# A change to a kernel

A Trainium2 kernel in raw Bass. Each change is traced through the code before it is run; then its result is given, and at the end why.

## The inputs

From the reference program:

~~~python
D_MODEL = 1024
BATCH = 1
SEQ = 256
DEPTH = 2
GRID_W = 64
N_MIXERS = 2
NORM_EPS = 1e-6
ROPE_THETA = 10000.0
RET_HEADS = 4
RET_DK = 256
RET_DV = 512
RET_QK = RET_HEADS * RET_DK
RET_V = RET_HEADS * RET_DV
RET_CHUNK = 128
ATT_HEADS = 8
ATT_KV_HEADS = 2
ATT_HD = 128
ATT_GROUP = ATT_HEADS // ATT_KV_HEADS
ATT_Q = ATT_HEADS * ATT_HD
ATT_KV = ATT_KV_HEADS * ATT_HD
Q_BLOCK = 128
D_FF = 2816
N_EXPERTS = 8
TOP_K = 2
D_FF_EXPERT = 3584
kernel_name = 'hybrid_retention_gqa_moe_adaln_encoder'
_drawn_inputs = setup_inputs
def setup_inputs(seed: int = 0) -> dict:
    key = jax.random.key(seed)
    ks = iter(jax.random.split(key, 40))
    D = D_MODEL
    def nrm(shape, scale):
        return jax.random.normal(next(ks), shape, jnp.float32) * scale
    def gain(n):
        return 1.0 + nrm((n,), 0.02)
    a = 5.0 + jnp.arange(RET_HEADS, dtype=jnp.float32)
    base_logit = jnp.log(2.0 ** a - 1.0)
    inp = {}
    inp['x'] = nrm((BATCH, SEQ, D), 1.0)
    inp['c'] = nrm((BATCH, D), 1.0)
    inp['l0_ada_w'] = nrm((D, 6 * D), 0.5 * D ** -0.5)
    inp['l0_ada_b'] = nrm((6 * D,), 0.01)
    inp['l0_norm1_g'] = gain(D)
    inp['l0_norm2_g'] = gain(D)
    inp['l0_ret_w_in'] = nrm((D, 2 * RET_QK + 2 * RET_V), D ** -0.5)
    inp['l0_ret_decay_logit'] = base_logit[None, :] + nrm((2, RET_HEADS), 0.01)
    inp['l0_ret_gn_g'] = gain(RET_V)
    inp['l0_ret_w_out'] = nrm((RET_V, D), RET_V ** -0.5)
    inp['l0_ffn_w_gate'] = nrm((D, D_FF), D ** -0.5)
    inp['l0_ffn_w_up'] = nrm((D, D_FF), D ** -0.5)
    inp['l0_ffn_w_down'] = nrm((D_FF, D), D_FF ** -0.5)
    inp['l1_ada_w'] = nrm((D, 6 * D), 0.5 * D ** -0.5)
    inp['l1_ada_b'] = nrm((6 * D,), 0.01)
    inp['l1_norm1_g'] = gain(D)
    inp['l1_norm2_g'] = gain(D)
    inp['l1_attn_w_qkv'] = nrm((D, ATT_Q + 2 * ATT_KV), D ** -0.5)
    inp['l1_attn_q_norm_g'] = gain(ATT_HD)
    inp['l1_attn_k_norm_g'] = gain(ATT_HD)
    inp['l1_attn_w_out'] = nrm((ATT_Q, D), ATT_Q ** -0.5)
    inp['l1_moe_w_router'] = nrm((D, N_EXPERTS), D ** -0.5)
    inp['l1_moe_b_router'] = nrm((N_EXPERTS,), 0.01)
    inp['l1_moe_w_gate'] = nrm((N_EXPERTS, D, D_FF_EXPERT), D ** -0.5)
    inp['l1_moe_w_up'] = nrm((N_EXPERTS, D, D_FF_EXPERT), D ** -0.5)
    inp['l1_moe_w_down'] = nrm((N_EXPERTS, D_FF_EXPERT, D), D_FF_EXPERT ** -0.5)
    inp['final_ada_w'] = nrm((D, 2 * D), 0.5 * D ** -0.5)
    inp['final_ada_b'] = nrm((2 * D,), 0.01)
    inp['final_norm_g'] = gain(D)
    return inp
def setup_inputs(seed=0):
    import zlib
    import numpy as np
    out = dict(_drawn_inputs(seed))
    spreads = {}
    factors = {'l0_ada_b': 3.97,
     'l0_norm1_g': 5.802,
     'l0_norm2_g': 5.995,
     'l0_ret_gn_g': 6.686,
     'l1_ada_b': 4.733,
     'l1_norm1_g': 8.0,
     'l1_norm2_g': 18.632,
     'l1_attn_q_norm_g': 8.0,
     'l1_attn_k_norm_g': 8.0,
     'l1_moe_b_router': 29.209,
     'final_ada_b': 4.39,
     'final_norm_g': 7.756}
    for name, (base, spread) in spreads.items():
        noise = np.random.default_rng([zlib.crc32(name.encode()), seed]).standard_normal(out[name].shape)
        drawn = base * np.exp(spread * noise) if base else spread * noise
        out[name] = jnp.asarray(drawn.astype(out[name].dtype))
    for name, factor in factors.items():
        out[name] = (out[name] * factor).astype(out[name].dtype)
    return out
~~~

## The kernel

This version passes the check below. Parts that the changes do not touch are left out, as marked.

~~~python
from contextlib import ExitStack
import numpy as np
import concourse.bass as bass
from concourse import mybir
P = 128
D = 1024
SEQ = 256
TT = SEQ // P
KT = D // P
GRID_W = 64
RH, RDK, RDV = 4, 256, 512
RQK, RV = RH * RDK, RH * RDV
W_IN = 2 * RQK + 2 * RV
AH, AKV, AHD = 8, 2, 128
QKV = (AH + 2 * AKV) * AHD
FF = 2816
E = 8
# ... lines 18 to 27 left out
UW = 2048
RING = 6
HRING = 3
CB = 512
U_RET = 0
N_IN = W_IN // CB
U_ROUT = U_RET + 2 * N_IN
FCH = 256
N_FF = FF // FCH
OUT_ORDER = ((0, 0), (0, 1), (0, 2), (1, 0), (1, 1), (1, 2), (0, 3), (1, 3))
U_FF = U_ROUT + 2 * (RV // CB)
# ... lines 39 to 44 stand in the diff
ECH = 512
N_EC = FE // ECH
# ... lines 47 to 51 left out
AC = 512
AK = KT // 2
A_IN = 8
A_FIN = A_IN
A_L1 = A_FIN + 4
A_FF = A_L1
A_AT = A_FF + N_FF - 1
# ... lines 59 to 62 left out
C_EPS = C_ONE + P
# ... lines 64 to 80 left out
        for half in range(2):
# ... lines 82 to 97 left out
def encoder(nc, x, l0_ada_w, l0_ada_b, l0_norm2_g, l0_ret_w_in, l0_ret_decay_logit,
# ... lines 99 to 103 left out
    with ctx:
# ... lines 105 to 113 left out
        def sem(name):
            return ctx.enter_context(nc.semaphore(name))
        stage = sb("stage", [RING, UW])
        lo = at("lo", [RING, UW], 0, F32R)
        hi = sb("hi", [HRING, UW], F32R)
# ... lines 119 to 143 left out
        warm = sb("warm", [8])
# ... lines 145 to 180 left out
        oT_hi = at("oT_hi", [AH, SEQ], R, F32R)
        oT_lo = at("oT_lo", [AH, SEQ], R + 8 * KW, F32R)
        qkv = at("qkv", [TT, QKV], R + 16 * KW)
# ... lines 184 to 188 left out
        probT = at("probT", [2, TT, SEQ], R + 50 * KW)
# ... lines 190 to 192 left out
        qtab = at("qtab", [2, TT, AHD], R + 62 * KW)
# ... lines 194 to 233 left out
        bank = ctx.enter_context(nc.psum_tensor("bank", [P, 8, 512], F32))
# ... lines 235 to 241 left out
        eps = cst[:, C_EPS:C_EPS + 1]
        w_load = [sem(f"w_load{i}") for i in range(RING)]
# ... lines 244 to 249 stand in the diff
        p_step = sem("p_step")
        p_acc = sem("p_acc")
# ... lines 252 to 263 left out
        a_out = sem("a_out")
# ... lines 265 to 316 left out
        arope = sem("arope")
# ... lines 318 to 324 left out
        at_pT = sem("at_pT")
        at_o = sem("at_o")
        o_hi = sem("o_hi")
        o_lo = sem("o_lo")
# ... lines 329 to 387 left out
        w_in_v, w_out_v = rows(l0_ret_w_in), rows(l0_ret_w_out)
        fg_v, fu_v, fd_v = rows(l0_ffn_w_gate), rows(l0_ffn_w_up), rows(l0_ffn_w_down)
# ... lines 390 to 401 left out
        def _(sp):
# ... lines 403 to 408 left out
            sp.sem_inc(y_sent, 1)
            sp.sem_inc(scale_done, 1)
            sp.sem_inc(h_ready, TT)
            sp.sem_inc(tr_done, 4)
            sp.sem_inc(hT_hi_done, 4)
            sp.sem_inc(hT_done, 4)
            sp.sem_inc(g_tr, 1)
            def load(b, src, more=0):
                sp.wait_ge(w_used, b + more + 1)
                nk = src.shape[1]
                dst_ap = stage[:, b % RING, :].rearrange("p (k n) -> p k n", k=nk)
                for ks in (slice(0, nk // 2), slice(nk // 2, nk)):
                    sp.dma_start(dst_ap[:, ks, :], src[:, ks, :]).then_inc(w_load[b % RING], 16)
            def load_pair(b, k0, cols, more=0):
                sp.wait_ge(w_used, b + more + 1)
                dst_ap = stage[:, b % RING, :].rearrange("p (k g n) -> p k g n", k=4, g=2)
                for g, wv in enumerate((fg_v, fu_v)):
                    sp.dma_start(dst_ap[:, :, g, :], wv[:, k0:k0 + 4, cols]).then_inc(w_load[b % RING], 16)
            def load_ada(c, half, w, bias, col, more=0):
                sp.wait_ge(a_free[half], c + 1 + more)
                sp.dma_start(ada_w[:, half], rows(w)[:, AK * half:AK * half + AK, bass.ds(col, AC)]).then_inc(a_load[half], 16)
                if half == 0:
                    sp.dma_start(ada_b[0:1, :], bias.unsqueeze(0)[:, bass.ds(col, AC)]).then_inc(a_load[half], 16)
            def load_pre(half, k):
                src = rows(l0_ada_w)[:, k, 0:2 * D].rearrange("p (s n) -> p s n", s=2)
                sp.dma_start(pre_w[half][:, k], src[:, :, half * HALF:(half + 1) * HALF]).then_inc(pre_load[half * KT + k], 16)
            def load_in(u):
                cc, kg = in_unit(u)
                load(U_RET + u, w_in_v[:, 4 * kg:4 * kg + 4, cc * CB:(cc + 1) * CB])
            sp.dma_start(vecs[:, :, :], columns.rearrange("p (a k) -> p a k", k=KT)).then_inc(c_in, 16)
            xv = x.rearrange("a (t p) d -> p (a t) d", p=P)
            for t in range(TT):
                sp.dma_start(xs[:, t, :], xv[:, t, :]).then_inc(x_in[t], 16)
            load_pre(0, 0)
# ... lines 443 to 449 stand in the diff
                    load_pre(1, k)
                load_in(u)
            sp.dma_start(cst[:, C_TRI:C_N], consts[:, C_TRI:C_N]).then_inc(table_in, 16)
            sp.wait_ge(b_zero, 1)
            for u in range(4, 2 * N_IN):
                load_in(u)
# ... lines 456 to 474 left out
            load_pair(U_FF, 0, slice(0, FCH))
# ... lines 476 to 492 stand in the diff
                kg, n = k // 2, k % 2
                load(U_AOUT + k, ao_v[:, 4 * kg:4 * kg + 4, n * CB:(n + 1) * CB])
            def load_gate_up(e, b, col, more):
                for m, wv in ((0, mg_v), (2, mu_v)):
                    for g in range(2):
                        load(b + m + g, wv[e, :, 4 * g:4 * g + 4, col] if isinstance(e, int) else
                             wv[bass.ds(e, 1), :, 4 * g:4 * g + 4, col].rearrange("a p k n -> p (a k) n"), more)
# ... lines 500 to 517 left out
            sp.wait_ge(r_meta, 1)
# ... lines 519 to 525 left out
            last = sp.value_load(meta[0:1, bass.ds(passes - 1, 1)], min_val=0, max_val=E - 1)
# ... lines 527 to 644 left out
        def _(act):
# ... lines 646 to 650 left out
            def high(b, more=0, occ=0):
                act.wait_ge(w_load[b % RING], 32 * (b // RING + 1) + occ * 32)
                if b not in (U_FF + 1, U_QKV + 1):
                    act.wait_ge(w_used, RING + b - HRING + 1 + more)
                nc.scalar.copy(hi_of(b), stage[:, b % RING, :]).then_inc(hi_done, 1)
            def ada_take(c, dst_ap, more=0):
                act.wait_ge(a_sum, 2 + c + 1 + more)
                nc.scalar.copy(dst_ap, bank[:, 3, :]).then_inc(a_out, 1)
            def mod_at(col):
                return mods[:, :, :, :].rearrange("p a b d -> p (a b d)")[:, bass.ds(col, AC)]
# ... lines 661 to 682 left out
            for t in range(TT):
# ... lines 684 to 688 left out
                nc.scalar.activation(root[:, t:t + 1], ssq[:, t:t + 1], ACT.Sqrt, scale=1.0 / D, bias=eps).then_inc(root_done, 1)
            for t in range(TT):
                act.wait_ge(p_rstd, t + 1)
                nc.scalar.activation(xr[:, t, :], xs[:, t, :], ACT.Copy, scale=rstd[:, t:t + 1]).then_inc(xr_done, 1)
# ... lines 693 to 704 left out
            def take_chunk(cc):
                act.wait_ge(w_used, RING + U_RET + in_ends(cc) + 1)
# ... lines 707 to 713 left out
            def q_take(h):
# ... lines 715 to 717 left out
                nc.scalar.copy(rqk[h][:, 0], bank[:, 4 if h else 7, :].rearrange("p (k n) -> p k n", k=2)).then_inc(qT_done, 1)
            def k_take(h):
                act.wait_ge(qk_tr, 2 * h + 2)
                nc.scalar.copy(rqk[h][:, 1], bank[:, 5 if h else 0, :].rearrange("p (k n) -> p k n", k=2)).then_inc(kT_done, 1)
# ... lines 722 to 728 stand in the diff
            high_pre(1)
            for u in range(4, 2 * N_IN + 1):
                cc = u // 2 - 2 if u >= 10 else u - 6
                high(U_RET + u)
# ... lines 733 to 753 left out
            def g_roots(h):
                act.wait_ge(mv_done, h + 1)
                i = slice(2 * h, 2 * h + 2)
                nc.scalar.activation(groot[:, i], gmv[:, i, 1], ACT.Sqrt, bias=eps).then_inc(groot_done, 1)
            def y_take(h):
                act.wait_ge(y_done, 2 * h + 2)
                act.wait_ge(st_done, 2 * h + 2)
                for t in range(TT):
                    nc.scalar.copy(proj[:, 4 + h, t, :], bank[:, (7, 2)[t], :]).then_inc(yraw_done, 1)
# ... lines 763 to 788 left out
            def fin_take(a):
# ... lines 790 to 792 left out
                act.wait_ge(a_out, 1 + A_FIN + a + 1)
                act.dma_start(fin_dram[0:1, a * AC:(a + 1) * AC], finrow[0:1, :]).then_inc(row_out, 16)
# ... lines 795 to 814 left out
            def f_silu_step(cc):
                act.wait_ge(w_used, RING + U_FF + 2 if isinstance(cc, int) and cc == 0 else cc * 3 + (RING + U_FF + 1))
                act.wait_ge(f_act, cc)
                nc.scalar.activation(fsil[:, :, :], bank[:, 0:2, 0:FCH], ACT.Silu).then_inc(f_silu, 1)
            def f_high_act(cc, dst=faT_hi):
                act.wait_ge(f_tr, cc + 1)
                nc.scalar.copy(dst[:, :, :], bank[:, 2, :].rearrange("p (k n) -> p k n", k=2)).then_inc(f_hi, 1)
            def f_chunk(it, q, pair):
                b = U_FF + 2 + 3 * q
                cc = it * 2 + 1 + q
                high(b, it * 6, it)
# ... lines 826 to 837 stand in the diff
            high(U_QKV - 1)
            f_silu_step(N_FF - 1)
# ... lines 840 to 845 stand in the diff
            high_T(2, (1,))
            high(U_QKV + 2)
            def head_roots(i):
                act.wait_ge(hsum, i + 1)
                hd = slice(AH, AH + AKV) if i == 0 else slice(4 * i - 4, 4 * i)
                nc.scalar.activation(ahs[:, :, 1, hd], ahs[:, :, 0, hd], ACT.Sqrt, scale=1.0 / AHD, bias=eps).then_inc(hroot, 1)
            def aq_take(i):
                act.wait_ge(aq_tr, i + 1)
                dst_ap = akT[:, :, :] if i == 0 else aqT[:, 2 * i - 2:2 * i, :]
                nc.scalar.copy(dst_ap, bank[:, AQ_BANK[i], :].rearrange("p (k n) -> p k n", k=2)).then_inc(aq_out, 1)
            def soft(h):
                act.wait_ge(at_max, h + 1)
                if h >= 2:
                    act.wait_ge(at_tr, h - 1)
                for t in range(TT):
                    ins = nc.scalar.activation(prob[:, h % 2, t, :], bank[:, 4 + h % 2, t * SEQ:(t + 1) * SEQ], ACT.Exp,
                                               bias=asm[:, h, 1, t:t + 1], scale=ahs[:, t, 3, h:h + 1],
                                               accum_out=asm[:, h, 2, t:t + 1])
                    ins.then_inc(at_exp, 1)
            def pT_take(h):
                act.wait_ge(at_tr, h + 1)
                if h >= 2:
                    act.wait_ge(at_o, h - 1)
# ... lines 869 to 875 stand in the diff
                nc.scalar.copy(hi_o(k), stage[:, b % RING, :]).then_inc(hi_done, 1)
            def qkv_copy(i):
                n = QKV_ORDER[i]
                act.wait_ge(w_used, RING + U_QKV + 2 * i + 2)
                for t in range(TT):
                    nc.scalar.copy(qkv[:, t, n * CB:(n + 1) * CB], bank[:, QKV_BANK[i][t], :]).then_inc(qkv_out, 1)
            def qkv_squares(i):
                if i:
                    act.wait_ge(hsum, i)
                cols = AKV * AHD if i == 0 else 4 * AHD
                for t in range(TT):
                    nc.scalar.activation(asq[:, t, 0:cols], bank[:, QKV_BANK[i][t], 0:cols], ACT.Square).then_inc(sq_done, 1)
# ... lines 888 to 897 left out
            qkv_squares(1)
            aq_take(1)
            act.wait_ge(w_used, RING + U_QKV + 4)
            high_o(2)
            head_roots(1)
# ... lines 903 to 928 stand in the diff
                act.wait_ge(h_ready, 2 * 3 + t + 1)
                act.dma_start(h_dram[t * P:(t + 1) * P, :], hs[:, t, :]).then_inc(hrow_out, 16)
                nc.scalar.copy(hh[:, t, :], hs[:, t, :]).then_inc(hh_done, 1)
            def high_e(b, more=0, occ=0):
                act.wait_ge(w_load[b % RING], 32 * (b // RING + 1) + occ * 32)
                nc.scalar.copy(hi_e(b), stage[:, b % RING, :]).then_inc(hi_done, 1)
# ... lines 935 to 941 left out
            act.wait_ge(w_used, RING + U_AOUT + 4)
# ... lines 943 to 950 left out
            def take_gathered(w):
                act.wait_ge(gath, w * 2 + 1)
                nc.scalar.copy(hg_hi[:, :, :], bank[:, 6:8, :].rearrange("p b (k n) -> p (b k) n", k=4)).then_inc(hg_hi_done, 1)
            def take_rows(w):
                act.wait_ge(g_tr, w + 1)
                act.wait_ge(w_used, w * UNITS_ITEM + (RING + U_MOE - 4))
                nc.scalar.copy(hg_hi[:, :, :], bank[:, 6:8, :].rearrange("p b (k n) -> p (b k) n", k=4)).then_inc(hg_hi_done, 1)
            def take_index(w, first=False):
                act.wait_ge(put_tr, w + 1)
                if first:
                    nc.scalar.copy(ix[:, 0:24], bank[:, 3, 0:24]).then_inc(put_done, 1)
# ... lines 962 to 1049 left out
        def _(dve):
# ... lines 1051 to 1055 left out
            def low(b, more=0):
                dve.wait_ge(hi_done, b + 1 + more)
                nc.vector.tensor_tensor(lo[:, b % RING, :], stage[:, b % RING, :],
                                        hi_of(b).bitcast(F32), ALU.subtract).then_inc(lo_done, 1)
            def ada(c, half, more=0):
                dve.wait_ge(a_load[half], (32, 16)[half] * (c + 1) + more * (32, 16)[half])
                if half == 0:
                    dve.wait_ge(a_sum, c + 1 + more)
                acc = ada_acc[:, c % 2, :]
                for j in range(AK):
                    k = AK * half + j
                    ins = nc.vector.scalar_tensor_tensor(out=acc, in0=ada_w[:, half, j, :], scalar=cact[:, k:k + 1],
                                                         in1=acc if k else ada_b[:, :], op0=ALU.mult, op1=ALU.add)
                    if k < KT - 1:
                        ins.then_inc(a_step, 1)
                        dve.wait_ge(a_step, (KT - 1) * c + k + 1 + more * (KT - 1))
                    else:
                        ins.then_inc(a_acc, 1)
                        dve.wait_ge(a_acc, c + 1 + more)
                dve.sem_inc(a_free[half], 1)
            def scale(s, took):
                m = mods[:, s % 2]
                dve.wait_ge(g_in, 16 * s)
                if took:
                    dve.wait_ge(a_out, 1 + took)
                nc.vector.scalar_tensor_tensor(out=m[:, 1, :], in0=m[:, 1, :], scalar=1.0, in1=normg[:, :],
                                               op0=ALU.add, op1=ALU.mult).then_inc(scale_done, 1)
# ... lines 1083 to 1117 left out
            def pre(half, ks):
                acc = pre_sum(half)
                for k in ks:
                    dve.wait_ge(pre_load[half * KT + k], 16)
# ... lines 1122 to 1126 left out
                    if k < KT - 1:
                        ins.then_inc(p_step, 1)
                        dve.wait_ge(p_step, (KT - 1) * half + k + 1)
# ... lines 1130 to 1143 left out
            def low_pre(half, k):
                j = AK * half + k
                dve.wait_ge(h0_hi, j + 1)
                nc.vector.tensor_tensor(hT_lo[:, j, :], yT[:, k, :], hT_hi[:, j, :].bitcast(F32),
                                        ALU.subtract).then_inc(h0_done, 1)
            dve.wait_ge(c_act, 1)
            pre(0, range(0, 1))
            for t in range(TT):
                dve.wait_ge(root_done, t + 1)
# ... lines 1153 to 1162 stand in the diff
                full_pre(0, k)
                low_pre(0, k)
            low(U_RET + 1)
# ... lines 1166 to 1176 stand in the diff
                link(nc.vector.tensor_scalar(dec[:, h], dst[:, 0], decln[:, h:h + 1], None, ALU.mult))
                nc.vector.scalar_tensor_tensor(out=dec[:, h], in0=dst[:, 1], scalar=decln[:, RH + h:RH + h + 1],
                                               in1=dec[:, h], op0=ALU.mult, op1=ALU.add).then_inc(arg_done, 1)
            for u in range(6, 2 * N_IN):
                low(U_RET + u)
                if u < 8:
                    ada(0, u - 6)
# ... lines 1184 to 1190 left out
            def fin(i):
                ada(A_FIN + i // 2, i % 2)
# ... lines 1193 to 1281 left out
            for n in range(2):
                for t in range(TT):
                    if n and t == 0:
                        dve.wait_ge(t0_done, 1)
                    else:
                        dve.wait_ge(w_used, RING + U_FF + n - 1)
                    seam_residual(0, t, n, bank[:, 6 * n + t, :])
                    out_scale(t, n)
# ... lines 1290 to 1296 stand in the diff
                nc.vector.tensor_tensor(fact[:, :, :], bank[:, 0:2, FCH:2 * FCH], fsil[:, :, :], ALU.mult).then_inc(f_act, 1)
            def f_low_act(cc, dst=faT_lo, part=faT_hi):
# ... lines 1299 to 1332 stand in the diff
            f_low_act(N_FF - 1, faT2_lo, faT2_hi)
            low(U_QKV + 1)
# ... lines 1335 to 1338 left out
            for t in range(TT):
                for n in range(2):
                    if t and n:
                        dve.wait_ge(w_used, RING + U_QKV)
                    else:
                        dve.wait_ge(t0_done, 2 + 2 * t + n)
                    seam_residual(1, t, n, bank[:, 4 + 2 * t + n, :])
# ... lines 1346 to 1353 stand in the diff
                    dve.wait_ge(a_load[half], (32, 16)[half] * (c + 1))
                if k == 0:
                    dve.wait_ge(a_sum, c + 1)
                acc = ada_acc[:, c % 2, :]
                ins = nc.vector.scalar_tensor_tensor(out=acc, in0=ada_w[:, half, k % AK, :], scalar=cact[:, k:k + 1],
                                                     in1=acc if k else ada_b[:, :], op0=ALU.mult, op1=ALU.add)
                if k < KT - 1:
                    ins.then_inc(a_step, 1)
                    dve.wait_ge(a_step, (KT - 1) * c + k + 1)
                else:
                    ins.then_inc(a_acc, 1)
                    dve.wait_ge(a_acc, c + 1)
                if k % AK == AK - 1:
                    dve.sem_inc(a_free[half], 1)
# ... lines 1368 to 1372 left out
            def head_rope(first, m, tab, ready):
                dve.wait_ge(qkv_out, ready)
                dve.wait_ge(tab_done, 8)
                x = qkv[:, :, first * AHD:(first + m) * AHD]
                xh = x.rearrange("p t (h d) -> p t h d", h=m)
                part = slice(first // 2 % 2 * 2 * AHD, (first // 2 % 2 * 2 + m) * AHD)
                c, sn = apc[:, :, part], aps[:, :, part]
                for z, j in ((c, 0), (sn, 1)):
                    ins = nc.vector.tensor_tensor(z.rearrange("p t (h d) -> p t h d", h=m), xh,
                                                  tab[:, j, :, :].unsqueeze(2).to_broadcast([P, TT, m, AHD]), ALU.mult)
                link(ins)
                x, c, sn = (z.rearrange("p t (g s i) -> p t g s i", s=2, i=32) for z in (x, c, sn))
                nc.vector.tensor_tensor(x[:, :, :, 0, :], c[:, :, :, 0, :], sn[:, :, :, 1, :], ALU.subtract)
                return nc.vector.tensor_tensor(x[:, :, :, 1, :], c[:, :, :, 1, :], sn[:, :, :, 0, :], ALU.add)
            def head_scales(i):
                dve.wait_ge(hroot, i + 1)
                hd = slice(AH, AH + AKV) if i == 0 else slice(4 * i - 4, 4 * i)
                link(nc.vector.reciprocal(ahs[:, :, 2, hd], ahs[:, :, 1, hd]))
                if i:
                    link(nc.vector.tensor_scalar(ahs[:, :, 3, hd], ahs[:, :, 2, hd], float(AHD) ** -0.5, None, ALU.mult))
            def low_o(k):
                b = U_AOUT + k
# ... lines 1395 to 1400 stand in the diff
            head_scales(0)
            kx = qkv[:, :, AH * AHD:(AH + AKV) * AHD].rearrange("p t (h d) -> p t h d", h=AKV)
# ... lines 1403 to 1408 stand in the diff
            low_o(0)
            head_scales(1)
            def row_max(h):
                dve.wait_ge(at_sc, h + 1)
                link(nc.vector.tensor_reduce(asm[:, h, 0, :], bank[:, 4 + h % 2, :].rearrange("p (t n) -> p t n", t=TT),
                                             AX.X, ALU.max))
                nc.vector.scalar_tensor_tensor(out=asm[:, h, 1, :], in0=asm[:, h, 0, :], scalar=-1.0,
                                               in1=ahs[:, :, 3, h], op0=ALU.mult, op1=ALU.mult).then_inc(at_max, 1)
            def row_norm(h):
                dve.wait_ge(at_exp, 2 * h + 2)
                link(nc.vector.reciprocal(asm[:, h, 3, :], asm[:, h, 2, :]))
                for t in range(TT):
                    p = prob[:, h % 2, t, :]
# ... lines 1422 to 1469 stand in the diff
                m = mods[:, 0, 2]
                for n in range(2):
                    cols = slice(n * CB, (n + 1) * CB)
                    if t == 0:
                        dve.wait_ge(ao_done, n + 1)
                    else:
                        dve.wait_ge(w_used, RING + U_AOUT + 3 + n)
# ... lines 1477 to 1487 left out
            def rows_low(t):
                dve.wait_ge(hh_done, t + 1)
                nc.vector.tensor_tensor(hl[:, t, :], hs[:, t, :], hh[:, t, :].bitcast(F32), ALU.subtract).then_inc(hl_done, 1)
            def low_e(b, more=0):
                dve.wait_ge(hi_done, b + 1 + more)
                nc.vector.tensor_tensor(lo[:, b % RING, :], stage[:, b % RING, :], hi_e(b).bitcast(F32),
                                        ALU.subtract).then_inc(lo_done, 1)
# ... lines 1495 to 1658 left out
            last = dve.value_load(meta[0:1, bass.ds(passes - 1, 1)], min_val=0, max_val=E - 1)
# ... lines 1660 to 1690 left out
        def _(pe):
            mm = nc.tensor.matmul
            def ada_sum(c, more=0):
                pe.wait_ge(a_acc, c + 1 + more)
                pe.wait_ge(a_out, c + 1 + more)
                mm(bank[:, 3, :], ones, ada_acc[:, c % 2, :], start=True, stop=True).then_inc(a_sum, 1)
# ... lines 1697 to 1773 left out
            for u in range(2 * N_IN):
# ... lines 1775 to 1777 left out
                product(U_RET + u, 0, 4, 4 * kg, hT_hi, hT_lo, [bank[:, PAIRS[cc % 3][t], :] for t in range(TT)],
                        kg == 0, kg == 1, each=h0_done if u in (0, 3) else None,
                        between={2: sum_second, 2 * N_IN - 1: turn_first}.get(u))
# ... lines 1781 to 1872 left out
            def f_down(b, more, cc, first, last, lhs=(faT_hi, faT_lo), between=None):
# ... lines 1874 to 1885 left out
                ins.then_inc(w_used, 1)
            for t in range(TT):
                turn(1, (t,), 0)
                for j in range(2):
# ... lines 1890 to 1895 left out
                    if t:
                        ins.then_inc(w_used, 1)
            f_turn(0)
            def f_chunk(b, more, cc, first, c, a=0):
                f_gate_up(b, more, cc)
                f_down(b + 2, more, cc - 1, first, False)
                ada_sum(c, a)
                f_turn(cc)
# ... lines 1904 to 1918 stand in the diff
                product(U_QKV + k, 0, 4, 4 * kg, hT_hi, hT_lo, [bank[:, QKV_BANK[i][t], :] for t in range(TT)],
                        kg == 0, kg == 1)
            def qkv_half(k, t):
                i, kg = k // 2, k % 2
                h, l = unit(U_QKV + k, 4)
# ... lines 1924 to 1927 left out
                if t == TT - 1:
                    ins.then_inc(w_used, 1)
            def aq_turn(i):
                pe.wait_ge(arope, i + 1)
# ... lines 1932 to 1944 left out
            def a_turn(h):
# ... lines 1946 to 1951 left out
                                                  prob[:, h % 2, t, k * P:(k + 1) * P], ident)
# ... lines 1953 to 1963 stand in the diff
                kg, n = k // 2, k % 2
                pe.wait_ge(lo_done, U_AOUT + k + 1)
                h = hi_o(k).rearrange("p (k n) -> p k n", k=4)
                l = lo[:, (U_AOUT + k) % RING, :].rearrange("p (k n) -> p k n", k=4)
                tok = slice(t * P, (t + 1) * P)
                for j in range(4):
                    ins = three(bank[:, 2 * n + t, :], oT_hi[:, 4 * kg + j, tok], oT_lo[:, 4 * kg + j, tok],
                                h[:, j, :], l[:, j, :], kg == 0 and j == 0, kg == 1 and j == 3)
                if t == TT - 1:
                    ins.then_inc(w_used, 1)
# ... lines 1974 to 1987 left out
            pe.wait_ge(aq_out, 2)
# ... lines 1989 to 1994 stand in the diff
                if h == 0:
                    pe.wait_ge(aq_out, 3)
                if h in (2, 4):
                    pe.wait_ge(aq_out, 4 + h // 4)
# ... lines 1999 to 2004 stand in the diff
                    a_values(h - 1)
                if h == 5:
                    pe.wait_ge(o_lo, 4)
                    ao_unit(0, 0)
# ... lines 2009 to 2018 stand in the diff
            for t in range(TT):
# ... lines 2020 to 2039 left out
            mm(bank[:, 2, 16:24], ones, rsm[:, 1, 8, :], start=False, stop=True).then_inc(r_rank, 1)
# ... lines 2041 to 2048 left out
            def unit_e(b, nk, more):
                pe.wait_ge(lo_done, b + 1 + more)
# ... lines 2051 to 2183 left out
def kernel(**inputs):
# ... lines 2185 to 2189 left out
    first = [given.pop("c"), given.pop("l0_norm1_g"), given["l0_ada_b"][0:2 * D]]
# ... lines 2191 to 2199 left out
~~~

## The check

Each version is built for the chip and then run in the instruction-level simulator with its race detector on. The run must end, and the outputs must be finite and agree with the reference within bounds. A version can fail by a data race, a semaphore race, a deadlock, NaN or inf, wrong values, a read of memory that it has not written, or a refusal by the build. The simulator fills memory that was never written with NaN and refuses most reads of bytes that still belong to an earlier tile.

## Change 1, to the kernel above

~~~diff
--- before.py
+++ after.py
@@ -39,6 +39,7 @@
 U_QKV = U_FF + 3 * N_FF
 QKV_ORDER = (2, 0, 1)
 AQ_BANK = (7, 3, 2, 3, 2)
+O_BANK = (7, 3, 7, 3, 7, 3, 7, 4)
 QKV_BANK = ((0, 1), (2, 4), (0, 1))
 U_AOUT = U_QKV + 2 * (QKV // CB)
 U_MOE = U_AOUT + 2 * (D // CB)
@@ -244,6 +245,8 @@
         hi_done = sem("hi_done")
         lo_done = sem("lo_done")
         w_used = sem("w_used")
+        w_first = sem("w_first")
+        hi_half = sem("hi_half")
         a_load = [sem(f"a_load{i}") for i in range(2)]
         a_free = [sem(f"a_free{i}") for i in range(2)]
         pre_load = [sem(f"pre_load{i}") for i in range(2 * KT)]
@@ -443,7 +446,10 @@
             sp.dma_start(cst[:, 0:C_TRI], consts[:, 0:C_TRI]).then_inc(const_in, 16)
             for k in range(1, KT):
                 load_pre(0, k)
-            load_in(0)
+            first = stage[:, 0, :].rearrange("p (k n) -> p k n", k=4)
+            sp.dma_start(first[:, 0:2, :], w_in_v[:, 0:2, 0:CB]).then_inc(w_first, 16)
+            sp.sem_inc(w_load[0], 16)
+            sp.dma_start(first[:, 2:4, :], w_in_v[:, 2:4, 0:CB]).then_inc(w_load[0], 16)
             load_in(1)
             for u, ks in ((2, range(0, 2)), (3, range(2, 8))):
                 for k in ks:
@@ -476,17 +482,26 @@
             load_pair(U_FF + 1, 4, slice(0, FCH))
             load_fin(6)
             load_fin(7)
-            with sp.Fori(0, (N_FF - 1) // 2) as it:
-                for q in range(2):
-                    b = U_FF + 2 + 3 * q
-                    cols = bass.ds(it * (2 * FCH) + (q + 1) * FCH, FCH)
-                    load_pair(b, 0, cols, it * 6)
-                    load_pair(b + 1, 4, cols, it * 6)
-                    load(b + 2, fd_v[:, bass.ds(it * 4 + 2 * q, 2), :], it * 6)
-                    for half in range(2):
-                        load_ada(A_FF + q, half, l1_ada_w, l1_ada_b, it * (2 * AC) + q * AC, it * 2)
+            def load_dense(it, q):
+                b = U_FF + 2 + 3 * q
+                cols = bass.ds(it * (2 * FCH) + (q + 1) * FCH, FCH)
+                load_pair(b, 0, cols, it * 6)
+                load_pair(b + 1, 4, cols, it * 6)
+                load(b + 2, fd_v[:, bass.ds(it * 4 + 2 * q, 2), :], it * 6)
+            load_dense(0, 0)
+            load_ada(A_FF, 0, l1_ada_w, l1_ada_b, 0)
+            load_dense(0, 1)
+            load_ada(A_FF, 1, l1_ada_w, l1_ada_b, 0)
+            load_ada(A_FF + 1, 0, l1_ada_w, l1_ada_b, AC)
+            with sp.Fori(0, (N_FF - 1) // 2 - 1) as it:
+                for q in range(2, 4):
+                    load_dense(it, q)
+                    load_ada(A_FF + q - 1, 1, l1_ada_w, l1_ada_b, it * (2 * AC) + (q - 1) * AC, it * 2)
+                    load_ada(A_FF + q, 0, l1_ada_w, l1_ada_b, it * (2 * AC) + q * AC, it * 2)
             load(U_QKV - 1, fd_v[:, 2 * (N_FF - 1):2 * N_FF, :])
             for k in range(6):
+                if k == 3:
+                    load_ada(A_AT - 1, 1, l1_ada_w, l1_ada_b, (A_AT - 1 - A_L1) * AC)
                 n, kg = QKV_ORDER[k // 2], k % 2
                 load(U_QKV + k, qkv_v[:, 4 * kg:4 * kg + 4, n * CB:(n + 1) * CB])
             for k in range(4):
@@ -722,7 +737,10 @@
             def decay(h):
                 act.wait_ge(arg_done, h + 1)
                 nc.scalar.activation(dec[:, h], dec[:, h], ACT.Exp, scale=-1.0).then_inc(dec_done, 1)
-            high(U_RET)
+            act.wait_ge(w_first, 16)
+            nc.scalar.copy(hi[:, 0, 0:UW // 2], stage[:, 0, 0:UW // 2]).then_inc(hi_half, 1)
+            act.wait_ge(w_load[0], 32)
+            nc.scalar.copy(hi[:, 0, UW // 2:UW], stage[:, 0, UW // 2:UW]).then_inc(hi_done, 1)
             high_pre(0)
             for u in range(1, 4):
                 high(U_RET + u)
@@ -826,12 +844,12 @@
                 f_silu_step(cc - 1)
                 high(b + 1, it * 6, it)
                 if pair:
-                    ada_take(A_FF + q - 1, mod_at(it * (2 * AC) + (q - 1) * AC), it * 2)
+                    ada_take(A_FF + q - 2, mod_at(it * (2 * AC) + (q - 2) * AC), it * 2)
                 f_high_act(cc - 1)
                 high(b + 2, it * 6, it)
             f_chunk(0, 0, False)
             fin_take(3)
-            f_chunk(0, 1, True)
+            f_chunk(0, 1, False)
             with act.Fori(1, (N_FF - 1) // 2) as it:
                 f_chunk(it, 0, True)
                 f_chunk(it, 1, True)
@@ -840,6 +858,7 @@
             high(U_QKV)
             f_high_act(N_FF - 1, faT2_hi)
             high(U_QKV + 1)
+            ada_take(A_AT - 2, mod_at((A_AT - 2 - A_L1) * AC))
             norm(2, (6, 8), (0,))
             high_T(2, (0,))
             norm(2, (6, 8), (1,))
@@ -869,7 +888,7 @@
                 nc.scalar.copy(probT[:, h % 2], bank[:, 6, :].rearrange("p (k n) -> p k n", k=2)).then_inc(at_pT, 1)
             def o_take(h):
                 act.wait_ge(at_o, h + 1)
-                nc.scalar.copy(oT_hi[:, h, :], bank[:, 7, 0:SEQ]).then_inc(o_hi, 1)
+                nc.scalar.copy(oT_hi[:, h, :], bank[:, O_BANK[h], 0:SEQ]).then_inc(o_hi, 1)
             def high_o(k):
                 b = U_AOUT + k
                 act.wait_ge(w_load[b % RING], 32 * (b // RING + 1))
@@ -903,26 +922,26 @@
             aq_take(2)
             soft(0)
             soft(1)
-            act.wait_ge(w_used, RING + U_QKV + 5)
-            high_o(3)
+            ada_take(A_AT - 1, mod_at((A_AT - 1 - A_L1) * AC))
+            nc.scalar.activation(warm[:, 5:6], eps, ACT.Sqrt)
+            act.wait_ge(w_used, RING + U_QKV + 6)
+            qkv_squares(2)
             qkv_copy(2)
             for h in range(AH):
                 pT_take(h)
+                if h == 0:
+                    head_roots(2)
+                if h + 2 < AH:
+                    soft(h + 2)
                 if h in (1, 3):
                     aq_take(3 + h // 2)
                 if h:
                     o_take(h - 1)
-                if h == AH - 1:
-                    ada_take(A_AT - 1, mod_at((A_AT - 1 - A_L1) * AC))
-                if h == 0:
-                    qkv_squares(2)
-                if h == 1:
-                    head_roots(2)
-                if h + 2 < AH:
-                    soft(h + 2)
-                if h == 3:
+                if h == 4:
                     act.wait_ge(r_in, 32)
                     nc.scalar.copy(wr_hl[:, :, 0:E], wr[:, :, :]).then_inc(r_w, 1)
+                if h == AH - 2:
+                    high_o(3)
             nc.scalar.activation(warm[:, 3:4], eps, ACT.Sqrt)
             o_take(AH - 1)
             def copy_rows(t):
@@ -1153,10 +1172,14 @@
                 ins = nc.vector.reciprocal(rstd[:, t:t + 1], root[:, t:t + 1])
                 ins.then_inc(p_rstd, 1)
             pre(0, range(1, KT))
+            dve.wait_ge(hi_half, 1)
+            nc.vector.tensor_tensor(lo[:, 0, 0:UW // 2], stage[:, 0, 0:UW // 2], hi[:, 0, 0:UW // 2].bitcast(F32), ALU.subtract)
+            dve.wait_ge(hi_done, 1)
+            nc.vector.tensor_tensor(lo[:, 0, UW // 2:UW], stage[:, 0, UW // 2:UW], hi[:, 0, UW // 2:UW].bitcast(F32),
+                                    ALU.subtract).then_inc(lo_done, 1)
             columns_pre(0)
             full_pre(0, 0)
             full_pre(0, 1)
-            low(U_RET)
             low_pre(0, 0)
             low_pre(0, 1)
             for k in (2, 3):
@@ -1166,11 +1189,12 @@
             pre(1, range(0, 2))
             low(U_RET + 2)
             pre(1, range(2, 8))
+            low(U_RET + 3)
             columns_pre(1)
             for k in range(AK):
                 full_pre(1, k)
                 low_pre(1, k)
-            for u in range(3, 6):
+            for u in range(4, 6):
                 low(U_RET + u)
             dve.wait_ge(table_in, 16)
             def decay_arg(h):
@@ -1290,7 +1314,6 @@
                     if n:
                         seam_shift(1, t)
                         low_T(1, (t,))
-            fin(6)
             def f_mul(cc):
                 dve.wait_ge(f_silu, cc + 1)
                 dve.wait_ge(f_tr, cc)
@@ -1299,34 +1322,34 @@
                 dve.wait_ge(f_hi, cc + 1)
                 nc.vector.tensor_tensor(dst[:, :, :], bank[:, 2, :].rearrange("p (k n) -> p k n", k=2),
                                         part[:, :, :].bitcast(F32), ALU.subtract).then_inc(f_lo, 1)
-            def f_units(it, q):
+            def f_units(it, q, between=None):
                 b = U_FF + 2 + 3 * q
                 cc = it * 2 + 1 + q
                 low(b, it * 6)
+                if between is not None:
+                    between()
                 f_mul(cc - 1)
                 low(b + 1, it * 6)
                 f_low_act(cc - 1)
                 low(b + 2, it * 6)
-            def f_pair(it):
+            def ada_slot(it, q):
+                ada(A_FF + q - 1, 1, it * 2)
+                ada(A_FF + q, 0, it * 2)
+            f_units(0, 0, between=lambda: fin(6))
+            fin(7)
+            ada(A_FF, 0)
+            f_units(0, 1)
+            ada_slot(0, 1)
+            last = (N_FF - 1) // 2 - 1
+            with dve.Fori(1, last) as it:
                 for q in range(2):
                     f_units(it, q)
-                    for half in range(2):
-                        ada(A_FF + q, half, it * 2)
-            f_units(0, 0)
-            fin(7)
-            for half in range(2):
-                ada(A_FF, half)
-            f_units(0, 1)
-            for half in range(2):
-                ada(A_FF + 1, half)
-            last = (N_FF - 1) // 2 - 1
-            with dve.Fori(1, last) as it:
-                f_pair(it)
+                    ada_slot(it, q)
             f_units(last, 0)
-            for half in range(2):
-                ada(A_AT - 2, half)
+            ada_slot(last, 0)
+            scale(2, A_L1 + 4)
             f_units(last, 1)
-            scale(2, A_L1 + 4)
+            ada(A_AT - 2, 1)
             low(U_QKV - 1)
             f_mul(N_FF - 1)
             low(U_QKV)
@@ -1346,8 +1369,6 @@
                 seam_scale(2, t, 6 + 2 * t)
                 seam_shift(2, t)
                 low_T(2, (t,))
-            low(U_QKV + 2)
-            low(U_QKV + 3)
             def ada_step(c, k):
                 half = k // AK
                 if k % AK == 0:
@@ -1395,6 +1416,12 @@
                 dve.wait_ge(hi_done, b + 1)
                 nc.vector.tensor_tensor(lo[:, b % RING, :], stage[:, b % RING, :], hi_o(k).bitcast(F32),
                                         ALU.subtract).then_inc(lo_done, 1)
+            low(U_QKV + 2)
+            for k in range(2):
+                ada_step(A_AT - 1, k)
+            low(U_QKV + 3)
+            for k in range(2, 5):
+                ada_step(A_AT - 1, k)
             link(head_rope(AH, AKV, ktab, TT))
             head_sums(0)
             low(U_QKV + 4)
@@ -1403,6 +1430,8 @@
             nc.vector.tensor_tensor(kx, kx, ahs[:, :, 2, AH:AH + AKV].unsqueeze(3).to_broadcast([P, TT, AKV, AHD]),
                                     ALU.mult).then_inc(arope, 1)
             low(U_QKV + 5)
+            for k in range(5, KT):
+                ada_step(A_AT - 1, k)
             head_rope(0, 2, qtab, 2 * TT).then_inc(arope, 1)
             head_rope(2, 2, qtab, 2 * TT).then_inc(arope, 1)
             head_sums(1)
@@ -1422,48 +1451,35 @@
                     nc.vector.tensor_scalar(p, p, asm[:, h, 3, t:t + 1], None, ALU.mult).then_inc(at_norm, 1)
             def o_low(h):
                 dve.wait_ge(o_hi, h + 1)
-                nc.vector.tensor_tensor(oT_lo[:, h, :], bank[:, 7, 0:SEQ], oT_hi[:, h, :].bitcast(F32),
+                nc.vector.tensor_tensor(oT_lo[:, h, :], bank[:, O_BANK[h], 0:SEQ], oT_hi[:, h, :].bitcast(F32),
                                         ALU.subtract).then_inc(o_lo, 1)
             row_max(0)
             row_max(1)
             low_o(1)
             row_norm(0)
             row_norm(1)
-            low_o(2)
-            head_rope(4, 2, qtab, 3 * TT).then_inc(arope, 1)
             row_max(2)
             head_sums(2)
             row_max(3)
-            ada_step(A_AT - 1, 0)
-            o_low(0)
+            head_rope(4, 2, qtab, 3 * TT).then_inc(arope, 1)
             head_scales(2)
             row_norm(2)
+            o_low(0)
             row_max(4)
-            ada_step(A_AT - 1, 1)
-            ada_step(A_AT - 1, 2)
+            row_norm(3)
+            head_rope(6, 2, qtab, 3 * TT).then_inc(arope, 1)
             o_low(1)
-            head_rope(6, 2, qtab, 3 * TT).then_inc(arope, 1)
-            row_norm(3)
-            row_max(5)
-            ada_step(A_AT - 1, 3)
-            ada_step(A_AT - 1, 4)
-            o_low(2)
-            row_norm(4)
-            row_max(6)
-            ada_step(A_AT - 1, 5)
-            o_low(3)
-            row_norm(5)
-            row_max(7)
-            ada_step(A_AT - 1, 6)
-            o_low(4)
-            low_o(3)
-            row_norm(6)
-            ada_step(A_AT - 1, 7)
+            for h in range(2, 5):
+                row_max(h + 3)
+                row_norm(h + 2)
+                o_low(h)
+            scale(3, A_AT)
+            low_o(2)
+            row_norm(7)
             o_low(5)
             dve.wait_ge(r_w, 1)
             nc.vector.tensor_tensor(wr_hl[:, :, E:2 * E], wr[:, :, :], wr_hl[:, :, 0:E].bitcast(F32), ALU.subtract).then_inc(r_w, 1)
-            row_norm(7)
-            scale(3, A_AT)
+            low_o(3)
             o_low(6)
             o_low(7)
             def residual_tile(t):
@@ -1904,15 +1920,15 @@
             f_gate_up(U_FF + 2, 0, 1)
             ada_sum(A_FIN + 3)
             f_down(U_FF + 4, 0, 0, True, False)
-            ada_sum(A_FF)
             f_turn(1)
-            f_chunk(U_FF + 5, 0, 2, False, A_FF + 1)
+            f_chunk(U_FF + 5, 0, 2, False, A_FF)
             with pe.Fori(1, (N_FF - 1) // 2 - 1) as it:
                 for q in range(2):
-                    f_chunk(U_FF + 2 + 3 * q, it * 6, it * 2 + 1 + q, False, A_FF + q, it * 2)
-            f_chunk(U_QKV - 7, 0, N_FF - 2, False, A_AT - 2)
+                    f_chunk(U_FF + 2 + 3 * q, it * 6, it * 2 + 1 + q, False, A_FF + q - 1, it * 2)
+            f_chunk(U_QKV - 7, 0, N_FF - 2, False, A_AT - 3)
             f_gate_up(U_QKV - 4, 0, N_FF - 1)
             f_down(U_QKV - 2, 0, N_FF - 2, False, False, between=lambda: f_turn(N_FF - 1))
+            ada_sum(A_AT - 2)
             f_down(U_QKV - 1, 0, N_FF - 1, False, True, lhs=(faT2_hi, faT2_lo))
             def qkv_unit(k):
                 i, kg = k // 2, k % 2
@@ -1953,11 +1969,11 @@
                 ins.then_inc(at_tr, 1)
             def a_values(h):
                 pe.wait_ge(at_pT, h + 1)
-                if h:
-                    pe.wait_ge(o_lo, h)
+                if h >= 2:
+                    pe.wait_ge(o_lo, h - 1)
                 vo = (AH + AKV + h // (AH // AKV)) * AHD
                 for k in range(TT):
-                    ins = mm(bank[:, 7, 0:SEQ], qkv[:, k, vo:vo + AHD], probT[:, h % 2, k, :],
+                    ins = mm(bank[:, O_BANK[h], 0:SEQ], qkv[:, k, vo:vo + AHD], probT[:, h % 2, k, :],
                              start=(k == 0), stop=(k == TT - 1))
                 ins.then_inc(at_o, 1)
             def ao_unit(k, t):
@@ -1989,6 +2005,7 @@
             a_scores(0)
             a_scores(1)
             aq_turn(2)
+            ada_sum(A_AT - 1)
             qkv_half(5, 0)
             qkv_half(5, 1)
             for h in range(AH):
@@ -1999,6 +2016,8 @@
                 if h + 2 < AH:
                     a_scores(h + 2)
                 a_turn(h)
+                if h == 1:
+                    pe.wait_ge(a_out, 1 + A_AT)
                 if h in (1, 3):
                     aq_turn(3 + h // 2)
                 if h:
@@ -2009,10 +2028,8 @@
                 if h == 6:
                     ao_unit(0, 1)
                     pe.wait_ge(aq_out, 5)
-                    ada_sum(A_AT - 1)
                 if h == 7:
                     ao_unit(1, 0)
-            pe.wait_ge(a_out, 1 + A_AT)
             a_values(AH - 1)
             ao_unit(1, 1)
             pe.wait_ge(o_lo, AH)
~~~

### Trace

1. Hunks in order.
- `O_BANK = (7,3,7,3,7,3,7,4)`; new semaphores `w_first`, `hi_half`.
- SP: unit 0 is loaded in two halves; the ada loads are staggered by half a chunk; chunk 21 half 1 moves into the QKV loads at `k == 3`.
- ACT: the copy into `hi[:, 0]` is split; `ada_take` runs one chunk later; `o_take` reads `O_BANK[h]`; the attention order changes.
- DVE: `low(U_RET)` is split; `fin(6)`, `ada_slot`, `scale(2)`, `ada_step(21, k)`, `low_o(2)`, `low_o(3)`, `scale(3)` move; `o_low` reads `O_BANK[h]`.
- PE: `ada_sum` is shifted; `a_values` waits `o_lo >= h - 1`; `ada_sum(21)` and the `a_out` wait move earlier.

Constants: N_IN = 12, U_ROUT = 24, U_FF = 32, N_FF = 11, U_QKV = 65, U_AOUT = 71, A_FF = A_L1 = 12, A_AT = 22.

2. Split load. `w_first` gets 16 from k 0:2, which is columns 0:1024 of slot 0, the range the first ACT copy reads. `w_load[0]` gets 16 from `sp.sem_inc` and 16 from the second DMA, so the wait for 32 needs both. The dropped `w_used` waits guarded only a first use. The second DVE subtraction carries `lo_done` and writes a range disjoint from the first. `low(3)` ahead of `columns_pre(1)` needs `high(3)`, which ACT issues before `high_pre(1)`, with `w_used >= 7` from unit 0. No cycle forms.

3. Ada order. SP loads 12h0, 12h1, 13h0, then in the loop (it 0, q 2) 13h1, 14h0, up to (it 3, q 3) 20h1, 21h0 (chunk 15 + 6, column 3·1024 + 3·512 = 9·512), then 21h1. DVE takes 12h0; 12h1, 13h0; its loop ends with 18h1, 19h0; `ada_slot(4, 0)` gives 19h1, 20h0; then 20h1. `ada_acc[:, c % 2]` alternates in the loop because `more` is even. PE sums 12, then 13 to 18 in the loop, 19, 20. ACT takes 12 and 13 at it = 1, 18 and 19 at it = 4, then 20. Counts agree.

4. Does `scale(2, 16)` stall? It waits `a_out >= 17`, which `scale(3, A_AT)` and `1 + A_AT` show to be the take of chunk 15, at it = 2. That lies before it.

5. Does SP block in the dense part? The load of 21h0 waits `a_free[0]` from DVE's 20h0, ahead of `f_units(4, 1)`. DVE's `ada(20, 1)` needs the load of 20h1, issued after units 61 to 63, and comes before `low(64)`. PE's `ada_sum(20)` follows `f_down(63)` and waits `a_out >= 21`, the take of 19, which ACT issues before `high(63)`. The load of 21h1 stands before unit 68. DVE reads it at k = 4, after `low(68)`, and `ada_step(21, 0)` waits `a_sum >= 22`, met by `ada_sum(20)`.

6. `ada_sum(21)` writes bank 3. It waits `a_acc >= 22`, which DVE reaches before `head_rope(0)`. Bank 3 held `aq_turn(1)`, and `pe.wait_ge(aq_out, 2)` precedes the sum. The next writers of bank 3 are `aq_turn(3)` at h = 1 and `a_values(1)` at h = 2. Both follow `pe.wait_ge(a_out, 23)`, raised by the take of chunk 21.

7. Banks of the values. `a_values(1)` into bank 3 runs at PE h = 2, after `pe.wait_ge(aq_out, 4)`, so `aq_take(3)` has read it. Heads 2 to 6 reuse the bank of head h − 2 behind `o_lo >= h - 1`. `o_low` follows `o_take` by `o_hi`. `a_values(7)` writes bank 4, last used by the scores of head 6; `soft(6)` precedes `pT_take(7)` on ACT and is ordered through `at_norm` and `at_tr`. `ao_unit` writes bank 2n + t: 0, 1, 2 within the loop. Bank 3 comes with `ao_unit(1, 1)` after `a_values(7)`.

8. Is bank 3 free for `ao_unit(1, 1)`? Its last readers are `o_take(5)` and `o_low(5)`. `a_values(7)` waits `o_lo >= 6`, which is `o_low(5)`. That wait closes it.

9. Does the attention order cycle? PE h = 1 runs `a_scores(3)`, `a_turn(1)`, `aq_turn(3)` (arope ≥ 4). DVE reaches `head_rope(4)` after `row_max(3)` (`at_sc >= 4`, issued earlier at h = 1) and `head_sums(2)` (squares precede the loop). ACT h = 0 runs `head_roots(2)`, needing `head_sums(2)` behind `row_max(2)`, which PE h = 0 feeds; then `soft(2)`. ACT h = 1 runs `soft(3)`, `aq_take(3)`, `o_take(0)`. PE h = 2 issues `a_scores(4)` after `aq_out >= 4`. DVE: `row_norm(2)`, `o_low(0)`, `row_max(4)`, `row_norm(3)`, `head_rope(6)`, `o_low(1)`. At PE h = 3, `a_turn(3)`, `aq_turn(4)` and `a_values(2)` (`o_lo >= 1`) are met. In the loop, `row_max(5)`, `row_norm(4)`, `o_low(2)`: `o_take(2)` is at ACT h = 3 after `soft(5)` and `aq_take(4)`, all reachable. `row_max(7)` needs PE h = 5, `o_low(4)` ACT h = 5. `ao_unit(1, 0)` needs `lo_done >= 73`, from `low_o(1)`. `low_o(3)` needs `high_o(3)` at ACT h = 6. The chain runs through.

10. `soft(h)` reads `ahs[:, t, 3, h]`. For heads 4 to 7 `head_scales(2)` writes it, before `row_max(4)`, whose `at_max` gates `soft(4)`. Both orders hold.

11. `qkv_squares(2)` and `head_rope(4)` share nothing printed: `asq`, `apc` and `aps` are declared in omitted lines, as is the body of `head_sums`. `qkv_squares(2)` waits `hsum >= 2` and `w_used >= 77`, the end of unit 70. `ao_unit(0, 0)` overwrites bank 0 only after `o_lo >= 4`, downstream of `qkv_copy(2)` on ACT.

12. `head_rope` scratch. `part` is 0 for first = 4 and 256 for first = 6. `head_rope(4)` overwrites `apc`/`aps` read by `head_rope(0)` on the same engine, with `link` waits in between. PE's `aq_turn(3)` reads `qkv` behind `arope`. `link` is not printed.

13. `high_o(3)` lost `act.wait_ge(w_used, 76)`, but it now follows the wait for 77 and `w_load`. It writes `hi_o(3)`, whose definition is omitted; moving it from before the loop to h = 6 changes which aliased attention buffers are live, and that cannot be tested from the printed lines.

14. `scale(3, 22)` waits `a_out >= 23`, long met. It rewrites `mods[:, 1, 1]` earlier than before. `warm[:, 5:6]` is a fresh column of a buffer of 8, fp32 Sqrt on ACT, a legal operand. The Exp after it needs a table reload, which the Trainium skill page "ScalarE: Activation LUTs" says the compiler back end places.

15. Take of chunk 20 writes `mods` flat column 4096, that is `mods[:, 1, 1]` if the shape is [2, 3, 1024], first half; chunk 21 the second half. Readers of `mods[:, 1, 1]` from the earlier scale finish before the dense loop. `scale(2)` uses set 0. PE's `ada_sum(20)` writes bank 3 while `f_down` uses 4 to 7 and `f_turn` bank 2; `aq_turn(1)` later rewrites bank 3, ordered after the take through `high_T(2)` on ACT and the QKV products.

16. Weighing. No wait lacks its increment and no cycle appeared. The riskiest new access is the use of bank 3 for odd heads among `ada_sum(21)`, `aq_turn(3)` and `ao_unit(1, 1)`; it is closed by `pe.wait_ge(a_out, 1 + A_AT)`, `pe.wait_ge(aq_out, 4 + h // 4)` and `pe.wait_ge(o_lo, h - 1)`. Remaining doubt lies in omitted aliases such as `hi_o(3)` and in the bare `sp.sem_inc(w_load[0], 16)` on a DMA semaphore. The forecast is a pass.

Verdict before the run: it passes the check (chance of passing: 62 in 100).

### Result

The version passed the check. It also gave the right result on a Trainium2 chip.

## Why change 1 passed

A near version failed with a data race:

~~~text
PsumBankConflict: PSUM bank conflict (core 0): PE WRITE(bank) and the earlier Activation READ(bank) both use PSUM bank 7, partitions 0-31, and nothing orders them: the earlier instruction is Activation instruction #254 and engine PE is only synchronized with Activation instructions through #253.
Prior Instruction I-1769 : ACT TensorCopy wait:S[at_o]>=1 out=[dt.float32r@oT_hi_106_set:[[2048, 128], [1, 256]]] in=[dt.float32@bank_set+3584:[[4096, 128], [1, 256]]]  update:S[o_hi]++1
[cut]
~~~

From that version to this one (the hunks that bear on the fault; 11 others are left out):

~~~diff
--- before.py
+++ after.py
@@ -40,4 +40,5 @@
 QKV_ORDER = (2, 0, 1)
 AQ_BANK = (7, 3, 2, 3, 2)
+O_BANK = (7, 3, 7, 3, 7, 3, 7, 4)
 QKV_BANK = ((0, 1), (2, 4), (0, 1))
 U_AOUT = U_QKV + 2 * (QKV // CB)
@@ -870,5 +889,5 @@
             def o_take(h):
                 act.wait_ge(at_o, h + 1)
-                nc.scalar.copy(oT_hi[:, h, :], bank[:, 7, h % 2 * SEQ:(h % 2 + 1) * SEQ]).then_inc(o_hi, 1)
+                nc.scalar.copy(oT_hi[:, h, :], bank[:, O_BANK[h], 0:SEQ]).then_inc(o_hi, 1)
             def high_o(k):
                 b = U_AOUT + k
@@ -1429,5 +1452,5 @@
             def o_low(h):
                 dve.wait_ge(o_hi, h + 1)
-                nc.vector.tensor_tensor(oT_lo[:, h, :], bank[:, 7, h % 2 * SEQ:(h % 2 + 1) * SEQ], oT_hi[:, h, :].bitcast(F32),
+                nc.vector.tensor_tensor(oT_lo[:, h, :], bank[:, O_BANK[h], 0:SEQ], oT_hi[:, h, :].bitcast(F32),
                                         ALU.subtract).then_inc(o_lo, 1)
             row_max(0)
@@ -1949,8 +1972,7 @@
                 if h >= 2:
                     pe.wait_ge(o_lo, h - 1)
-                o = h % 2 * SEQ
                 vo = (AH + AKV + h // (AH // AKV)) * AHD
                 for k in range(TT):
-                    ins = mm(bank[:, 7, o:o + SEQ], qkv[:, k, vo:vo + AHD], probT[:, h % 2, k, :],
+                    ins = mm(bank[:, O_BANK[h], 0:SEQ], qkv[:, k, vo:vo + AHD], probT[:, h % 2, k, :],
                              start=(k == 0), stop=(k == TT - 1))
                 ins.then_inc(at_o, 1)
~~~

The weak place is `a_values`, whose wait was loosened from `o_lo >= h` to `pe.wait_ge(o_lo, h - 1)`. Head h is then ordered only after the readers of head h − 2, and `o_take(h - 1)` and `o_low(h - 1)` may still be reading. `O_BANK = (7, 3, 7, 3, 7, 3, 7, 4)` keeps this right, because neighbouring heads never share a bank.

The near version used the two halves of one bank, `bank[:, 7, o:o + SEQ]` with `o = h % 2 * SEQ`. In the message, I-1769 waits on `at_o>=1` and reads `bank_set+3584`, which is 7·512, so it is `o_take(0)`. The PE write is likely `a_values(1)`, which has no `o_lo` wait. Activation #253 is likely `aq_take(3)`, the instruction just before `o_take(0)`. In the kernel before the change, `pe.wait_ge(o_lo, h)` protected bank 7.

The rule comes from the Trainium skill page "PSUM — Partial Sum Buffer": two engines on one bank and quadrant collide even at different columns. The message agrees with it.

Bank 3 has other users. `pe.wait_ge(a_out, 1 + A_AT)` and `pe.wait_ge(aq_out, 4 + h // 4)` clear it before head 1. `o_lo >= 6` clears it before `ao_unit(1, 1)`.

The trace in hindsight. Steps 6 to 8 decided it by ordering the users that they name of banks 3, 4 and 7. The trace never stated that `O_BANK` is what separates `a_values(1)` from `o_take(0)`.

Step 5 is false in "`a_sum >= 22`, met by `ada_sum(20)`". `ada_take` waits for `2 + c + 1`, so `ada_sum(c)` brings the count to c + 3, and 22 comes from `ada_sum(19)`.

Among the steps that rested on left-out lines are 7 (the `a_turn` wait), 11, 12 (`link`), 13 (`hi_o`), 14 (the unused `warm` column) and 15 (`mods` shape, `f_down` banks).

The pass settles `hi_o(3)` and `sp.sem_inc(w_load[0], 16)` for the checker. The chip run gave the right result with both.

To carry over. When a PE wait is loosened so that a matmul may overlap the evacuation of the previous result, check that the two sit in different PSUM banks, not in different columns of one bank. Then list every other user of the newly taken bank and find the wait that clears each one.
